# A change to a kernel

A Trainium2 kernel in raw Bass. Each change is traced through the code before it is run; then its result is given, and at the end why.

## The inputs

From the reference program:

~~~python
D_MODEL = 1024
BATCH = 1
SEQ = 512
DEPTH = 1
DEC_BATCH = 1
DEC_SEQ = 64
PAST_LEN = 1024
CHUNK = 64
D_MIX = D_MODEL
D_POOL = D_MIX // 2
POOL_WINDOWS = (2, 4, 8, 16)
N_POOL_GROUPS = len(POOL_WINDOWS)
POOL_GROUP_W = D_POOL // N_POOL_GROUPS
POOL_HIST = max(POOL_WINDOWS) - 1
D_FOX = D_MIX - D_POOL
FOX_HEADS = 8
FOX_HEAD_DIM = D_FOX // FOX_HEADS
Q_BLOCK = 128
N_MEM = 256
MEM_HEADS = 4
MEM_HEAD_DIM = D_MODEL // MEM_HEADS
D_FF = ((8 * D_MODEL // 3 + 127) // 128) * 128
CONV_W = 3
D_IN = D_POOL + 3 * D_FOX + FOX_HEADS
FORGET_BIAS = 3.0
EPS = 1e-6
kernel_name = 'hybrid_pool_fox_stream_encoder_step'
_drawn_inputs = setup_inputs
def setup_inputs(seed: int = 0) -> dict:
    key = jax.random.key(seed)
    ks = jax.random.split(key, 32)
    f32 = jnp.float32
    nrm = lambda k, shape, s: jax.random.normal(k, shape, f32) * s
    inp = {
        'x_prompt': nrm(ks[0], (BATCH, SEQ, D_MODEL), 1.0),
        'x_sample': nrm(ks[1], (DEC_BATCH, DEC_SEQ, D_MODEL), 1.0),
        'cache_fox_k': nrm(ks[2], (DEPTH, DEC_BATCH, PAST_LEN, FOX_HEADS, FOX_HEAD_DIM), 1.0),
        'cache_fox_v': nrm(ks[3], (DEPTH, DEC_BATCH, PAST_LEN, FOX_HEADS, FOX_HEAD_DIM), 1.0),
        'cache_fox_logf': jax.nn.log_sigmoid(FORGET_BIAS + nrm(ks[4], (DEPTH, DEC_BATCH, PAST_LEN, FOX_HEADS), 1.0)),
        'state_pool': nrm(ks[5], (DEPTH, DEC_BATCH, POOL_HIST, D_POOL), 1.0),
        'state_ffn_conv': nrm(ks[6], (DEPTH, DEC_BATCH, CONV_W - 1, D_FF), 1.0),
        'cache_mem_k': nrm(ks[7], (DEPTH, DEC_BATCH, N_MEM, MEM_HEADS, MEM_HEAD_DIM), 1.0),
        'cache_mem_v': nrm(ks[8], (DEPTH, DEC_BATCH, N_MEM, MEM_HEADS, MEM_HEAD_DIM), 1.0),
        'mem_prompt': nrm(ks[9], (BATCH, N_MEM, D_MODEL), 1.0),
        'g_mix': 1.0 + nrm(ks[10], (DEPTH, D_MODEL), 0.05),
        'w_in': nrm(ks[11], (DEPTH, D_MODEL, D_IN), D_MODEL ** -0.5),
        'b_f': FORGET_BIAS + nrm(ks[12], (DEPTH, FOX_HEADS), 0.5),
        'w_pool': nrm(ks[13], (DEPTH, N_POOL_GROUPS, POOL_GROUP_W, POOL_GROUP_W), POOL_GROUP_W ** -0.5),
        'pool_scale': 1.0 + nrm(ks[14], (DEPTH, D_POOL), 0.1),
        'w_o': nrm(ks[15], (DEPTH, D_MIX, D_MODEL), D_MIX ** -0.5),
        'g_xq': 1.0 + nrm(ks[16], (DEPTH, D_MODEL), 0.05),
        'g_mkv': 1.0 + nrm(ks[17], (DEPTH, D_MODEL), 0.05),
        'w_mq': nrm(ks[18], (DEPTH, D_MODEL, D_MODEL), D_MODEL ** -0.5),
        'w_mk': nrm(ks[19], (DEPTH, D_MODEL, D_MODEL), D_MODEL ** -0.5),
        'w_mv': nrm(ks[20], (DEPTH, D_MODEL, D_MODEL), D_MODEL ** -0.5),
        'w_mo': nrm(ks[21], (DEPTH, D_MODEL, D_MODEL), D_MODEL ** -0.5),
        'g_ffn': 1.0 + nrm(ks[22], (DEPTH, D_MODEL), 0.05),
        'w_up': nrm(ks[23], (DEPTH, D_MODEL, 2 * D_FF), D_MODEL ** -0.5),
        'conv_w': nrm(ks[24], (DEPTH, CONV_W, D_FF), CONV_W ** -0.5),
        'conv_b': nrm(ks[25], (DEPTH, D_FF), 0.01),
        'w_down': nrm(ks[26], (DEPTH, D_FF, D_MODEL), D_FF ** -0.5),
        'g_final': 1.0 + nrm(ks[27], (D_MODEL,), 0.05),
    }
    return inp
def setup_inputs(seed=0):
    import zlib
    import numpy as np
    out = dict(_drawn_inputs(seed))
    spreads = {}
    factors = {'cache_fox_logf': 3.535, 'g_xq': 8.0, 'conv_b': 8.0}
    for name, (base, spread) in spreads.items():
        noise = np.random.default_rng([zlib.crc32(name.encode()), seed]).standard_normal(out[name].shape)
        drawn = base * np.exp(spread * noise) if base else spread * noise
        out[name] = __import__('jax').numpy.asarray(drawn.astype(out[name].dtype))
    for name, factor in factors.items():
        out[name] = (out[name] * factor).astype(out[name].dtype)
    return out
~~~

## The kernel

This version passes the check below. Parts that the changes do not touch are left out, as marked.

~~~python
from contextlib import ExitStack
import concourse.bass as bass
from concourse import mybir
from concourse.alu_op_type import AluOpType as ALU
ACT = mybir.ActivationFunctionType
F32 = mybir.dt.float32
F32R = mybir.dt.float32r
X = mybir.AxisListType.X
P = 128
EPS = 1e-6
MASKED = -1e30
DMA_SCRATCH = 3072
# ... lines 13 to 26 left out
def build(nc, a, o):
    TP, D = a["x_prompt"].shape[1:]
    TS = a["x_sample"].shape[1]
    T = TP + TS
    H = T // 2
    KT = D // P
# ... lines 33 to 39 left out
    MEM, MH, MD = a["cache_mem_k"].shape[2:]
    MT = MEM // P
# ... lines 42 to 49 left out
    assert sum(c[1] for c in CHUNKS) == NF
    W_V, W_QK, W_U, W_O, W_MK, W_MQ, W_MV, W_MO = 0, 4, 12, 16, 24, 32, 40, 48
    A_QK, A_U, A_POOL, A_O, A_MQ, A_MO = 0, 8, 12, 16, 24, 32
    W_UP, W_DOWN, A_UP, A_DOWN = [], [], [], []
    w_all, a_all = 56, 40
    for _, nf in CHUNKS:
# ... lines 56 to 76 left out
    with ctx:
# ... lines 78 to 80 left out
        at = {}
        here = [0]
        def place(name, shape, dtype=F32):
            size = 4
            for s in shape[1:]:
                size *= s
            at[name] = here[0]
            here[0] += (size + 31) // 32 * 32
            assert here[0] <= slab_bytes, (name, here[0], slab_bytes)
            return nc.alloc_sbuf_tensor_at(name, shape, dtype, offset=slab_at + at[name])
# ... lines 91 to 94 left out
        a_hi, a_lo = (x[:, 0:KT * T].rearrange("p (k t) -> p k t", k=KT) for x in flat_a)
        flat_b = [place(f"b_{s}", [P, KT * T + P - TS], F32R) for s in ("hi", "lo")]
        b_hi, b_lo = (x[:, 0:KT * T].rearrange("p (k t) -> p k t", k=KT) for x in flat_b)
        ident = place("ident", [P, P])
# ... lines 99 to 143 left out
        here[0] = at["decay_p"]
# ... lines 145 to 155 left out
        here[0] = at["prob_p"]
        v_out = place("v_out", [P, NT + 1, DFOX])
        z = place("z", [HEADS, T])
        z_abs = place("z_abs", [HEADS, T])
        z_min = place("z_min", [HEADS, T])
# ... lines 161 to 164 left out
        assert here[0] <= at["wf_raw"]
        here[0] = phase
        x_t = place("x_t", [P, KT, T])
        mem_at = here[0]
        mem_hi = place("mem_hi", [P, KT, MEM], F32R)
        mem_lo = place("mem_lo", [P, KT, MEM], F32R)
        here[0] = mem_at
        diff_hi = place("diff_hi", [P, 2, T], F32R)
        diff_lo = place("diff_lo", [P, 2, T], F32R)
        here[0] = at["mem_lo"] + 4 * KT * MEM
        gate_tok = place("gate_tok", [P, NT + 1, HEADS])
        assert here[0] <= at["k_new"]
        here[0] = at["decay_p"]
        sum_a = place("sum_a", [P, U_S + TS])
        sum_b = place("sum_b", [P, U_S + TS])
        diff = place("diff", [P, 2, T])
        pool_tok = place("pool_tok", [NHIST, 2, DPOOL])
        assert here[0] <= at["pt_hi"]
        here[0] = at["decay_p"]
        mem_squares = place("mem_squares", [P, MT, D])
        assert here[0] <= at["pool_tok"]
        here[0] = at["pt_hi"]
# ... lines 187 to 190 left out
        assert here[0] <= at["prob_s"]
        here[0] = at["prob_s"]
        x_again = place("x_again", [P, NT + 1, D])
        assert here[0] <= at["u_all"]
        here[0] = slab_bytes - 3 * 4 * T - 96
        gained = place("gained", [P, T])
# ... lines 197 to 202 stand in the diff
        mp = place("mp", [P, 2, 4, MEM])
        mpt_hi = place("mpt_hi", [P, MT, TP], F32R)
        mpt_lo = place("mpt_lo", [P, MT, TP], F32R)
        here[0] = mem_at + 2 * 4 * KT * MEM
        kv_tok = place("kv_tok", [P, MT, D])
        mk_hi = place("mk_hi", [P, 2, KT, MEM], F32R)
        mk_lo = place("mk_lo", [P, 2, KT, MEM], F32R)
        mv_hi = place("mv_hi", [P, 2, MT, D], F32R)
        mv_lo = place("mv_lo", [P, 2, MT, D], F32R)
        assert here[0] <= tail, (here[0], tail)
        here[0] = mem_at
# ... lines 214 to 216 left out
        up_b = place("up_b", [P, T])
# ... lines 218 to 220 left out
        hidden = place("hidden", [P, T])
# ... lines 222 to 226 left out
        ps = [ctx.enter_context(nc.psum_tensor(f"ps{n}", [P, 2, 512], F32)) for n in range(4)]
        ACC, SC, OB = ps[0:2], ps[2], ps[3]
# ... lines 229 to 270 left out
        kv_out, kv_free, kv_hi = sem("kv_out"), sem("kv_free"), sem("kv_hi")
        kv_lo, cached_lo = sem("kv_lo"), sem("cached_lo")
# ... lines 273 to 275 left out
        ms_done, ms_max, ms_exp, ms_prob = sem("ms_done"), sem("ms_max"), sem("ms_exp"), sem("ms_prob")
        mt_done, mt_hi, mt_ready = sem("mt_done"), sem("mt_hi"), sem("mt_ready")
        mo_done, mo_hi, mo_ready = sem("mo_done"), sem("mo_hi"), sem("mo_ready")
# ... lines 279 to 287 left out
        block = ctx.enter_context(nc.Block())
        def halves(acc):
            return acc[:, :, 0:H]
        def by_half(x):
            return x.rearrange("p (h t) -> p h t", h=2)
        def three(mm, out, w, x, first, last):
# ... lines 294 to 302 stand in the diff
                    for h in range(2):
                        mm = nc.tensor.matmul(acc[:, h, 0:H], w[slot][:, c], x[:, k, h * H:h * H + H],
                                              start=(k == 0 and w is w_hi and x is x_hi),
                                              stop=(k == total - 1 and w is w_lo))
            if feature_tiles[-1] == total - 1:
                mm.then_inc(weight_used, 1)
        def round_weights(eng, n, slot):
            eng.wait_ge(weight_landed[slot], (n // 2) * 16 + 16 if isinstance(n, int) else n * 8 + (16 - 8 * slot))
            if not isinstance(n, int) or n >= 2:
                eng.wait_ge(weight_used, n - 1)
            nc.scalar.activation(w_hi[slot][:], w_raw[slot][:], ACT.Copy).then_inc(weight_hi_ready, 1)
        def rest_of_weights(eng, n, slot):
            eng.wait_ge(weight_hi_ready, n + 1)
            nc.vector.tensor_tensor(w_lo[slot][:], w_raw[slot][:], w_hi[slot][:].bitcast(F32),
                                    ALU.subtract).then_inc(weight_lo_ready, 1)
        def minus(out, x, hi):
            return nc.vector.tensor_tensor(out, x, hi, ALU.subtract)
        def scaled_minus(out, x, scale, hi):
            return nc.vector.scalar_tensor_tensor(out, x, scale, hi, ALU.mult, ALU.subtract)
        def f32(x):
            return x.bitcast(F32)
# ... lines 324 to 368 left out
        U_ORDER = [3, 2, 1, 0]
# ... lines 370 to 381 left out
        def output_pieces(n):
            j, m = divmod(n, OUTPUTS)
            bank = OB[:, m % 2]
            k = GROUPS + j
            if m < 2:
                r = slice(m * DH, m * DH + DH)
                return [(lambda x, r=r: x[r, k, 0:TP], bank[r, :])]
            return [(lambda x, h=h: x[h * DH:h * DH + DH, k, TP:T],
                     bank[h * DH:h * DH + DH, h * DH:h * DH + TS]) for h in range(2)]
        def window(engine, g, after):
            src, end = u_all[:, g, :], U_S + TS
            for k in range(g + 1):
                dst, lo = (sum_a, sum_b)[k % 2], 2 ** (k + 1) - 1
                ins = engine.tensor_tensor(dst[:, lo:end], src[:, lo:end], src[:, lo - 2 ** k:end - 2 ** k], ALU.add)
# ... lines 396 to 403 left out
        def take_turns(eng, copy, w, which):
            for n in which:
# ... lines 406 to 410 left out
                if kind == "k":
                    r = P if m < NT else TS
                    ins = copy(k_tok[0:r, m, :], bank[0:r, :])
                elif kind == "u":
                    ins = copy(pool_tok[:, m, :], bank[0:NHIST, :])
                elif kind == "f":
                    for t in range(NT + 1):
                        r = P if t < NT else TS
                        ins = copy(gate_tok[0:r, t, :], bank[0:r, t * HEADS:t * HEADS + HEADS])
                elif kind == "x":
                    ins = copy(x_t[:, m, 0:TP], bank)
# ... lines 422 to 435 stand in the diff
        def _(sp):
            sp.dma_start(rows_in[0:KT, 0, :], a["g_mix"][0].rearrange("(k p) -> k p", p=P)).then_inc(g_mix_landed, 16)
            for t in (NT, 0, 1, 2, 3):
                x = a["x_prompt"][0, t * P:t * P + P, :] if t < NT else a["x_sample"][0]
                sp.dma_start(x_tok[0:x.shape[0], t, :], x).then_inc(x_landed[t], 16)
            sp.dma_start(rows_in[0:3 * NF, 1, :], a["conv_w"][0].rearrange("j (f p) -> (j f) p", p=P)).then_inc(more_rows_landed, 16)
# ... lines 442 to 444 left out
            def load(n, slot, source, shape=None):
                if not isinstance(n, int) or n >= 2:
                    sp.wait_ge(weight_lo_ready, n - 1)
                dst = w_raw[slot][:]
                if shape is not None:
                    dst = dst[:, 0:shape[0] * shape[1]].rearrange("p (k c) -> p k c", k=shape[0])
                sp.dma_start(dst, source).then_inc(weight_landed[slot], 16)
            v_cols = slice(DPOOL + 2 * DFOX, DPOOL + 3 * DFOX)
# ... lines 453 to 469 left out
            def by_columns(n0, w, k=KT, off=(0, P), step=2 * P, rounds=KT // 2):
                source = w.rearrange(cols_k, p=P)
                with sp.Fori(0, rounds) as i:
                    for c in range(2):
                        load(i * 2 + (n0 + c), c, source[:, :, bass.ds(i * step + off[c], P)], (k, P))
            def by_rows(n0, w, r0, rounds):
                with sp.Fori(0, rounds) as i:
# ... lines 477 to 494 left out
        def _(pool):
# ... lines 496 to 513 left out
            for x in flat_a + flat_b:
                nc.gpsimd.memset(f32(x[:, KT * T:]), 0.0).then_inc(consts_ready, 1)
# ... lines 516 to 581 left out
            pool.wait_ge(kv_out, 2)
# ... lines 583 to 586 left out
            pool.wait_ge(kv_out, 4)
            pool.dma_start(o["mem_v_prompt"][0, 0].rearrange("(t p) h d -> p t (h d)", p=P), kv_tok[:]).then_inc(stored, 16)
            pool.wait_ge(stored, 16 * 10)
            pool.wait_ge(kv_lo, 1)
            pool.dma_start(kv_tok[:], a["cache_mem_v"][0, 0].rearrange("(t p) h d -> p t (h d)", p=P)).then_inc(cv_landed, 16)
            for t in range(MT):
                pool.wait_ge(kv_hi, 2 + t)
                nc.gpsimd.tensor_tensor(mv_lo[:, 1, t, :], kv_tok[:, t, :], f32(mv_hi[:, 1, t, :]),
                                        ALU.subtract).then_inc(cached_lo, 1)
# ... lines 596 to 601 left out
        def _(act):
# ... lines 603 to 606 left out
            def copy(out, x, scale=1.0):
                return nc.scalar.activation(out, x, ACT.Copy, scale=scale)
# ... lines 609 to 619 left out
            copy(a_hi[:, :, TP:T], x_gained_s[:]).then_inc(hs_hi_ready, 1)
            round_weights(act, 0, 0)
            for k in range(KT):
# ... lines 623 to 625 left out
                copy(a_hi[:, k, 0:TP], (SC[:, 1], OB[:, 0])[k % 2], g_mix[:, k:k + 1]).then_inc(h_hi_ready, 1)
# ... lines 627 to 630 left out
            copy(wf_hi[:, :, 0:HEADS], wf_raw[:]).then_inc(wf_hi_ready, 1)
# ... lines 632 to 634 left out
            for t in (NT, 0, 1, 2, 3):
# ... lines 636 to 638 left out
                copy(v_out[0:r, t, :], bank).then_inc(v_copied, 1)
# ... lines 640 to 643 left out
            def finish_q(j):
                n, b, acc = W_QK + 2 * j, j % 2, ACC[0]
# ... lines 646 to 654 left out
            def finish_k(j):
                n, b, acc = W_QK + 2 * j + 1, j % 2, ACC[j == 0]
                act.wait_ge(weight_used, n + 1)
                copy(by_half(k_hi[:, b, :]), halves(acc))
                copy(by_half(k_new[:, j, :]), halves(acc)).then_inc(qk_hi_ready, 1)
# ... lines 660 to 663 left out
            for s in range(STEPS):
# ... lines 665 to 668 left out
                if e == 6 and j < PAIRS:
# ... lines 670 to 672 left out
                    copy(vc_hi[:], vc_raw[:]).then_inc(vc_hi_ready, 1)
# ... lines 674 to 686 left out
                for t in turns_of(s):
                    what = TURNS[t]
                    act.wait_ge(turn_done, t + 1)
                    if what[0] == "K":
                        if what[1] >= 1:
                            act.wait_ge(scores_done, ENTRIES * what[1])
                        copy(kc_hi[:, what[2] * 512:what[2] * 512 + 512], TB[t % 2]).then_inc(turn_hi_ready, 1)
                    else:
# ... lines 695 to 698 left out
                        copy(pt_hi[0:rows, t % 2, 0:width], TB[t % 2][0:rows, 0:width]).then_inc(turn_hi_ready, 1)
# ... lines 700 to 710 left out
            def pool_operand(n):
# ... lines 712 to 714 left out
                copy(diff_hi[:, n % 2, :], diff[:, n % 2, :]).then_inc(diff_hi_ready, 1)
            def pool_result(n):
                g = U_ORDER[n]
                act.wait_ge(pool_done, n + 1)
                copy(by_half(b_hi[:, g, :]), halves(ACC[n % 2]), pool_scale[:, g:g + 1]).then_inc(pool_hi_ready, 1)
# ... lines 720 to 723 left out
            copy(wp_hi[:], wp_raw[:]).then_inc(wp_hi_ready, 1)
# ... lines 725 to 740 left out
            for q in range(4):
                n = len(MISCS) - 4 + q
                act.wait_ge(misc_turned, n + 1)
                for c in range(2):
                    k = 2 * q + c
                    ins = copy(mem_hi[:, k, :], MISC[n % 4][:, c * MEM:c * MEM + MEM], g_mkv[:, k:k + 1])
                ins.then_inc(misc_taken[0], 1)
            def residual_steps(w0, first, sums):
                with act.Fori(0, KT // 2) as i:
                    for c in range(2):
                        k = i * 2 + c
                        round_weights(act, k + (w0 + 2), c)
                        act.wait_ge(gained_ready, k + (first + 1))
                        copy((a_hi if first == 0 else b_hi)[:, bass.ds(k, 1), :].rearrange("p k t -> p (k t)"),
                             gained[:]).then_inc(act_hi_ready, 1)
                        act.wait_ge(sum_ready, k + sums)
                        nc.scalar.activation(squares[:], x_t[:, bass.ds(k, 1), :].rearrange("p k t -> p (k t)"),
# ... lines 758 to 768 left out
            root(1, ACC[1])
            act.wait_ge(mem_stat_dve, 1)
            act.wait_ge(stored, 16 * 8)
            for t in range(MT):
                copy(kv_tok[:, t, :].rearrange("p (b c) -> p b c", b=2), (SC, OB)[t][:], stat[:, 20 + t:21 + t]).then_inc(kv_out, 1)
            with act.Fori(0, KT // 2) as i:
                for c in range(2):
                    k = i * 2 + c
                    round_weights(act, k + (W_MQ + 2), c)
                    act.wait_ge(acc_free, k + (A_MQ + 1))
                    copy(b_hi[:, bass.ds(k, 1), :].rearrange("p k t -> p (k t)"), gained[:], MSCALE).then_inc(mq_hi, 1)
            def memory_keys(s):
                for q in range(4):
# ... lines 782 to 788 stand in the diff
                                               bias=stat[0:r, 28 + q:29 + q], accum_out=stat[0:r, 32 + q:33 + q])
                ins.then_inc(ms_exp, 1)
            for k in range(KT):
                round_weights(act, W_MV + 2 + k, k % 2)
                if k in (0, 3):
                    memory_keys(k // 3)
                if k == 5:
                    exponentials_of(0)
            act.wait_ge(weight_used, W_MV + KT)
            for t in range(MT):
                bank = (SC, OB)[t]
                copy(kv_tok[:, t, :].rearrange("p (b c) -> p b c", b=2), bank[:], stat[:, 20 + t:21 + t]).then_inc(kv_out, 1)
            act.wait_ge(kv_out, 4)
            copy(mv_hi[:, 0], kv_tok[:]).then_inc(kv_hi, 1)
# ... lines 803 to 819 stand in the diff
            root(2, SC)
            nc.scalar.activation(stat[:, 60:61], stat[:, 61:62], ACT.Silu)
            for k, (f0, nf) in enumerate(CHUNKS):
                with act.Fori(0, nf) as i:
                    round_weights(act, i * 2 + (W_UP[k] + 2), 0)
                    act.wait_ge(gate_ready, i + (f0 + 1))
# ... lines 826 to 831 left out
                    copy(a_hi[:, bass.ds(i, 1), :].rearrange("p k t -> p (k t)"), hidden[:]).then_inc(hidden_hi, 1)
# ... lines 833 to 837 left out
            copy(conv_tok[:], MISC[0][0:4 * NF, 0:P]).then_inc(conv_tok_ready, 1)
# ... lines 839 to 847 left out
        def _(dve):
# ... lines 849 to 853 left out
            bank = OB[:, 1]
# ... lines 855 to 869 left out
            minus(a_lo[:, :, TP:T], x_gained_s[:], f32(a_hi[:, :, TP:T])).then_inc(hs_lo_ready, 1)
            rest_of_weights(dve, 0, 0)
            for k in range(KT):
# ... lines 873 to 875 left out
                scaled_minus(a_lo[:, k, 0:TP], (SC[:, 1], OB[:, 0])[k % 2], g_mix[:, k:k + 1],
                             f32(a_hi[:, k, 0:TP])).then_inc(h_lo_ready, 1)
# ... lines 878 to 880 left out
            minus(wf_lo[:, :, 0:HEADS], wf_raw[:], f32(wf_hi[:, :, 0:HEADS])).then_inc(wf_ready, 1)
            dve.wait_ge(consts_ready, 10)
            nc.vector.tensor_copy(ident_r[:], ident[:]).then_inc(masks_split, 1)
# ... lines 884 to 897 left out
            for n, t in enumerate((NT, 0, 1, 2, 3)):
                bank = (ACC[t // 2][:, t % 2] if t < NT else SC[0:TS, 0])
                lo, hi = (v_lo[:, t, :], v_hi[:, t, :]) if t < NT else (own_lo[:], own_hi[:])
                dve.wait_ge(v_copied, n + 1)
                minus(lo, bank, f32(hi)).then_inc(v_free, 1)
            dve.wait_ge(gate_done, 1)
            nc.vector.tensor_scalar(by_half(z[:]), OB[0:HEADS, :, 0:H], b_f[:], None, add).then_inc(gate_dve, 1)
# ... lines 905 to 910 left out
            nc.vector.tensor_copy(log_s[:, 0:PAST].rearrange("h (b t) -> h b t", b=2), SC[0:HEADS]).then_inc(gate_dve, 1)
            nc.vector.tensor_copy(log_s[:, PAST:KEYS], logf[:, TP:T]).then_inc(gate_dve, 1)
# ... lines 913 to 915 left out
            def finish_q(j):
                b, acc = j % 2, ACC[0]
# ... lines 918 to 924 left out
            def finish_k(j):
                b, acc = j % 2, ACC[j == 0]
                dve.wait_ge(qk_hi_ready, 2 * j + 2)
                minus(by_half(k_lo[:, b, :]), halves(acc), by_half(f32(k_hi[:, b, :]))).then_inc(acc_free, 1)
            def finish_u(n, slot):
                g, acc = U_ORDER[n], ACC[slot]
# ... lines 931 to 933 left out
                nc.vector.tensor_copy(u_all[:, g, U_S:U_S + TS], acc[:, 1, TP - H:H]).then_inc(acc_free, 1)
# ... lines 935 to 938 left out
            for s in range(STEPS):
# ... lines 940 to 971 left out
                if e == 7 and j < PAIRS:
                    dve.wait_ge(vc_hi_ready, j + 1)
                    minus(vc_lo[:], vc_raw[:], f32(vc_hi[:])).then_inc(vc_ready, 1)
# ... lines 975 to 980 left out
                for t in turns_of(s):
                    what = TURNS[t]
                    dve.wait_ge(turn_hi_ready, t + 1)
                    if what[0] == "K":
                        c = slice(what[2] * 512, what[2] * 512 + 512)
                        minus(kc_lo[:, c], TB[t % 2], f32(kc_hi[:, c])).then_inc(turn_ready, 1)
# ... lines 987 to 998 left out
            def mix(n):
                g = U_ORDER[n]
                w = 2 ** (g + 1)
                total, u, d = (sum_a, sum_b)[g % 2], u_all[:, g, :], diff[:, n % 2, :]
# ... lines 1003 to 1016 left out
            def mixed_low(n):
                dve.wait_ge(diff_hi_ready, n + 1)
                minus(diff_lo[:, n % 2, :], diff[:, n % 2, :], f32(diff_hi[:, n % 2, :])).then_inc(diff_lo_ready, 1)
# ... lines 1020 to 1029 left out
            minus(wp_lo[:], wp_raw[:], f32(wp_hi[:])).then_inc(wp_ready, 1)
# ... lines 1031 to 1057 left out
            def residual_steps(w0, first, gain, lo, hi):
                nc.vector.memset(square_sum[:], 0.0).then_inc(sum_ready, 1)
                with dve.Fori(0, KT // 2) as i:
                    for c in range(2):
                        k = i * 2 + c
                        rest_of_weights(dve, k + (w0 + 2), c)
                        dve.wait_ge(weight_used, k + (w0 + 1))
                        x = flat(x_t, k)
                        nc.vector.tensor_tensor(by_half(x), by_half(x), halves(ACC[c]), add).then_inc(acc_free, 1)
                        dve.wait_ge(acc_free, k + ((A_O if first == 0 else A_MO) + 1))
                        nc.vector.tensor_tensor(gained[:], x, gain[:, bass.ds(k, 1)].to_broadcast([P, T]),
                                                mult).then_inc(gained_ready, 1)
                        dve.wait_ge(act_hi_ready, k + (first + 1))
                        minus(flat(lo, k), gained[:], f32(flat(hi, k)))
                        dve.wait_ge(squared, k + (first + 1))
                        nc.vector.tensor_tensor(square_sum[:], square_sum[:], squares[:], add).then_inc(sum_ready, 1)
# ... lines 1074 to 1078 left out
            residual_steps(W_O, 0, g_xq, a_lo, a_hi)
# ... lines 1080 to 1086 left out
            with dve.Fori(0, KT // 2) as i:
                for c in range(2):
# ... lines 1089 to 1092 left out
                    nc.vector.tensor_tensor(by_half(gained[:]), halves(ACC[c]), by_half(inv_rms[:]), mult).then_inc(acc_free, 1)
                    dve.wait_ge(mq_hi, k + 1)
                    scaled_minus(flat(b_lo, k), gained[:], MSCALE, f32(flat(b_hi, k))).then_inc(mq_ready, 1)
            def memory_keys(s):
                for q in range(4):
                    dve.wait_ge(mk_hi_done, 4 * s + q + 1)
                    k = slice(2 * q, 2 * q + 2)
# ... lines 1100 to 1111 stand in the diff
                    ins = nc.vector.tensor_scalar(mp[0:r, s % 2, q, :], mp[0:r, s % 2, q, :],
                                                  stat[0:r, 36 + q:37 + q], None, mult)
                ins.then_inc(ms_prob, 1)
            for k in range(KT):
                rest_of_weights(dve, W_MV + 2 + k, k % 2)
                if k in (0, 3):
                    memory_keys(k // 3)
                if k == 5:
                    maxima(0)
                    normalise(0)
            dve.wait_ge(kv_hi, 1)
            minus(mv_lo[:, 0], kv_tok[:], f32(mv_hi[:, 0])).then_inc(kv_lo, 1)
# ... lines 1124 to 1140 stand in the diff
            root(2)
            dve.wait_ge(rms_ready, 2)
            for k, (f0, nf) in enumerate(CHUNKS):
                with dve.Fori(0, nf) as i:
                    f = i + f0
                    fc = bass.ds(f, 1)
                    rest_of_weights(dve, i * 2 + (W_UP[k] + 2), 0)
                    dve.wait_ge(weight_used, i * 2 + (W_UP[k] + 1))
                    acc = ACC[0]
                    nc.vector.tensor_tensor(gate[:, 2:2 + H], acc[:, 0, 0:H], inv_rms[:, 0:H], mult)
                    nc.vector.tensor_tensor(gate[:, 2 + H:2 + TP], acc[:, 1, 0:TP - H], inv_rms[:, H:TP], mult)
                    nc.vector.tensor_tensor(gate[:, GAP + 2:TE], acc[:, 1, TP - H:H], inv_rms[:, TP:T], mult).then_inc(acc_free, 1)
# ... lines 1153 to 1166 left out
                    nc.vector.tensor_tensor(by_half(up_b[:]), halves(ACC[1]), by_half(inv_rms[:]), mult).then_inc(acc_free, 1)
# ... lines 1168 to 1170 left out
                    nc.vector.tensor_tensor(hidden[:, TP:T], silu[:, GAP:GAP + TS], up_b[:, TP:T], mult).then_inc(hidden_ready, 1)
                    dve.wait_ge(hidden_hi, f + 1)
                    minus(flat(a_lo, i), hidden[:], f32(flat(a_hi, i))).then_inc(hidden_free, 1)
                    rest_of_weights(dve, i * 2 + (W_UP[k] + 3), 1)
                def down(k_, n, c):
                    dve.wait_ge(weight_used, n + 1)
                    x = flat(x_t, k_)
                    nc.vector.tensor_tensor(by_half(x), by_half(x), halves(ACC[c]), add).then_inc(acc_free, 1)
# ... lines 1179 to 1195 left out
        def _(pe):
            mm, turn = nc.tensor.matmul, nc.tensor.transpose
# ... lines 1198 to 1200 left out
            turn(bank[:, 0:KT], rows_in[0:KT, 0, :], ident[0:KT, 0:KT]).then_inc(cols_turned, 1)
# ... lines 1202 to 1260 left out
            for s in range(STEPS):
# ... lines 1262 to 1318 left out
                if 0 <= g < N_ENTRIES:
# ... lines 1320 to 1333 left out
                    for c in range(n_k):
                        at_c = n_0 + c
                        for vx, px in ((0, pt_hi), (0, pt_lo), (1, pt_hi)):
                            if eg < 2 * NT:
                                v, pp = (v_hi, v_lo)[vx][:, c, feats], px[:, t % 2, c * P:c * P + P]
                            elif eg < ENTRIES - 1:
                                v, pp = (vc_hi, vc_lo)[vx][:, at_c, :], px[:, t % 2, c * P:c * P + P]
                            else:
                                v, pp = (own_hi, own_lo)[vx][:, feats], px[0:TS, t % 2, 0:P]
# ... lines 1343 to 1360 left out
            def misc_turn(n):
# ... lines 1362 to 1366 left out
                if kind == "k":
                    r = P if m < NT else TS
                    for j in range(PAIRS):
                        ins = turn(bank[0:r, j * P:j * P + P], k_new[:, j, m * P:m * P + r], ident[:])
                elif kind == "u":
                    end = (NHIST + TP, U_S + TS)[m]
                    for g in range(GROUPS):
                        ins = turn(bank[0:NHIST, g * P:g * P + P], u_all[:, g, end - NHIST:end], ident[:])
                elif kind == "f":
                    for t in range(NT + 1):
                        r = P if t < NT else TS
                        ins = turn(bank[0:r, t * HEADS:t * HEADS + HEADS], logf[:, t * P:t * P + r], ident[0:HEADS, 0:HEADS])
                elif kind == "x":
                    pe.wait_ge(misc_landed, 16 * (NT + 1))
                    for t in range(NT):
                        ins = turn(bank[:, t * P:t * P + P], x_again[:, t, m * P:m * P + P], ident[:])
                elif kind == "xs":
                    for k in range(KT):
                        ins = turn(bank[:, k * TS:k * TS + TS], x_again[0:TS, NT, k * P:k * P + P], ident[0:TS, 0:TS])
                else:
                    pe.wait_ge(mem_landed, 16)
                    for c in range(2):
                        for t in range(MT):
                            ins = turn(bank[:, c * MEM + t * P:c * MEM + t * P + P],
                                       mem_tok[:, t, (2 * m + c) * P:(2 * m + c) * P + P], ident[:])
# ... lines 1392 to 1398 left out
            pool_map(2)
            pool_map(3)
            for n in MIDDLE:
                misc_turn(n)
            def mean(n, value, bank):
                pe.wait_ge(sum_ready, value)
# ... lines 1405 to 1418 stand in the diff
                project(c, b_hi, b_lo, ACC[c], range(KT), KT)
                if c == 0:
                    for n in LATE:
                        misc_turn(n)
            project_all(W_O + 2, A_O + 2, b_hi, b_lo, rounds=KT // 2 - 1)
            def memory_tile(n, slot, k, first, last):
                pe.wait_ge(weight_lo_ready, n + 1)
                for t in range(MT):
                    for h in range(2):
                        for x, w in ((mem_hi, w_hi), (mem_lo, w_hi), (mem_hi, w_lo)):
                            ins = mm((SC, OB)[t][:, h], x[:, k, t * P:t * P + P], w[slot][:, h * 512:h * 512 + 512],
                                     start=(first and x is mem_hi and w is w_hi), stop=(last and w is w_lo))
# ... lines 1431 to 1435 left out
            mean(1, KT + 1, ACC[1])
            for k in range(KT // 2, KT):
                memory_tile(W_MK + k, k % 2, k, False, k == KT - 1)
            project_all(W_MQ, A_MQ, a_hi, a_lo, second=(root_done, 1))
            def memory_keys(s):
                pe.wait_ge(acc_free, A_MQ + KT)
                if s == 0:
                    pe.wait_ge(kv_out, 2)
# ... lines 1444 to 1446 left out
                for q in range(4):
                    for c in range(2):
                        for t in range(MT):
                            ins = turn(ACC[q // 2][:, q % 2, c * MEM + t * P:c * MEM + t * P + P],
                                       kv_tok[:, t, (2 * q + c) * P:(2 * q + c) * P + P], ident[:])
                    ins.then_inc(mk_turned, 1)
            def scores(s):
# ... lines 1454 to 1463 stand in the diff
            for k in range(KT):
                memory_tile(W_MV + k, k % 2, k, k == 0, k == KT - 1)
                if k in (0, 3):
                    memory_keys(k // 3)
                if k == 5:
# ... lines 1469 to 1515 stand in the diff
                for f in range(KT):
                    if c == 0:
                        pe.wait_ge(sum_ready, KT + 2 + f + 1)
                    project(c, b_hi, b_lo, ACC[c], [f], KT)
                if c == 0:
                    mean(2, 2 * KT + 2, SC)
            for k, (f0, nf) in enumerate(CHUNKS):
                project_all(W_UP[k] + 2 * (k == 0), A_UP[k] + 2 * (k == 0), b_hi, b_lo, rounds=nf - (k == 0))
                pe.wait_ge(hidden_free, f0 + nf)
                project_all(W_DOWN[k], A_DOWN[k], a_hi, a_lo, total=nf, ready=(hidden_free, f0 + nf + 1))
            turn(MISC[0][0:4 * NF, 0:P], a_last[:].rearrange("p s f -> p (s f)"), ident[:]).then_inc(conv_turned, 1)
            pe.wait_ge(acc_free, a_all)
            for t in range(NT + 1):
# ... lines 1529 to 1533 left out
                for k in range(KT):
                    ins = turn(final_bank(t)[0:r, k // 4, k % 4 * P:k % 4 * P + P], x_t[:, k, t * P:t * P + r], ident[:])
# ... lines 1536 to 1539 left out
def declare(nc, shapes):
    a = {n: nc.dram_tensor(f"in_{n}", shapes[n], F32, kind="ExternalInput").ap() for n in _INS}
    depth, batch, past, heads, dh = shapes['cache_fox_k']
    _, tp, d = shapes['x_prompt']
# ... lines 1544 to 1565 left out
~~~

## The check

Each version is built for the chip and then run in the instruction-level simulator with its race detector on. The run must end, and the outputs must be finite and agree with the reference within bounds. A version can fail by a data race, a semaphore race, a deadlock, NaN or inf, wrong values, a read of memory that it has not written, or a refusal by the build. The simulator fills memory that was never written with NaN and refuses most reads of bytes that still belong to an earlier tile.

## Change 1, to the kernel above

~~~diff
--- before.py
+++ after.py
@@ -197,6 +197,12 @@
         squares = place("squares", [P, T])
         square_sum = place("square_sum", [P, T])
         tail = at["gained"]
+        here[0] = at["gained"]
+        spt_hi = place("spt_hi", [P, MT, MH * TS], F32R)
+        assert here[0] <= at["squares"]
+        here[0] = at["squares"]
+        spt_lo = place("spt_lo", [P, MT, MH * TS], F32R)
+        assert here[0] <= at["square_sum"]
         here[0] = at["a_hi"]
         mem_tok = place("mem_tok", [P, MT, D])
         here[0] = mem_at
@@ -294,9 +300,9 @@
             mm(out, w[0], x[0], start=first, stop=False)
             mm(out, w[0], x[1], start=False, stop=False)
             return mm(out, w[1], x[0], start=False, stop=last)
-        def project(slot, x_hi, x_lo, acc, feature_tiles, total, ready=None):
+        def project(slot, x_hi, x_lo, acc, feature_tiles, total, ready=None, late=1):
             for k in feature_tiles:
-                if ready is not None and k == total - 1:
+                if ready is not None and k == total - late:
                     nc.tensor.wait_ge(*ready)
                 c = slice(k * P, k * P + P)
                 for w, x in ((w_hi, x_hi), (w_hi, x_lo), (w_lo, x_hi)):
@@ -422,14 +428,20 @@
                 else:
                     ins = copy(x_t[:, :, TP:T], bank.rearrange("p (k t) -> p k t", k=KT))
                 ins.then_inc(misc_taken[w], 1)
+        SAMPLE = MH - 1
+        def head_of(s):
+            return min(s, MH - 1)
         def memory_scores(s):
-            return (ACC[1], SC)[s % 2]
+            return (ACC[1], SC, ACC[0])[2 * s % 3]
         def memory_bank(m):
-            if m < MH:
-                return ACC[0][:]
-            return ACC[0][:, 0].rearrange("p (k t) -> p k t", k=KT)
+            return (ACC[1], SC, ACC[0])[(2 * m + 2) % 3]
+        def memory_result(m):
+            bank = memory_bank(m)
+            return bank[:, 0].rearrange("p (k t) -> p k t", k=KT) if m == SAMPLE else bank[:]
         def memory_output(x, m):
-            return x[:, 2 * m:2 * m + 2, 0:TP] if m < MH else x[:, :, TP:T]
+            return x[:, :, TP:T] if m == SAMPLE else x[:, 2 * head_of(m):2 * head_of(m) + 2, 0:TP]
+        def turned_probs(m):
+            return (spt_hi, spt_lo, MH * TS) if m == SAMPLE else (mpt_hi, mpt_lo, TP)
         def final_bank(t):
             return ps[(t + 1) % 4]
         @block.sync
@@ -782,7 +794,7 @@
                     act.wait_ge(mk_turned, 4 * s + q + 1)
                     copy(mk_hi[:, s, 2 * q:2 * q + 2, :], ACC[q // 2][:, q % 2].rearrange("p (k m) -> p k m", k=2)).then_inc(mk_hi_done, 1)
             def exponentials_of(s):
-                r = P if s < MH else TS
+                r = TS if s == SAMPLE else P
                 act.wait_ge(ms_max, s + 1)
                 for q in range(4):
                     ins = nc.scalar.activation(mp[0:r, s % 2, q, :], memory_scores(s)[0:r, q // 2, q % 2 * MEM:q % 2 * MEM + MEM], ACT.Exp,
@@ -803,17 +815,17 @@
             for s in range(MH + 1 + 2):
                 if 1 <= s <= MH:
                     exponentials_of(s)
+                if 1 <= s <= MH + 1:
+                    m = s - 1
+                    hi, _, w = turned_probs(m)
+                    act.wait_ge(mt_done, m + 1)
+                    copy(hi[:], OB[:, :, 0:w]).then_inc(mt_hi, 1)
                 if s >= 2:
                     m = s - 2
                     act.wait_ge(mo_done, m + 1)
-                    copy(memory_output(a_hi, m), memory_bank(m)).then_inc(mo_hi, 1)
-                if 1 <= s <= MH + 1:
-                    m = s - 1
-                    w = TP if m < MH else MH * TS
-                    act.wait_ge(mt_done, m + 1)
-                    copy(mpt_hi[:, :, 0:w], OB[:, :, 0:w]).then_inc(mt_hi, 1)
-                if s in (3, 4):
-                    t = s - 3
+                    copy(memory_output(a_hi, m), memory_result(m)).then_inc(mo_hi, 1)
+                if s in (2, 3):
+                    t = s - 2
                     act.wait_ge(cv_landed, 16)
                     copy(mv_hi[:, 1, t, :], kv_tok[:, t, :]).then_inc(kv_hi, 1)
             residual_steps(W_MO, KT, KT + 2)
@@ -1100,12 +1112,12 @@
                     minus(mk_lo[:, s, k, :], ACC[q // 2][:, q % 2].rearrange("p (k m) -> p k m", k=2),
                           f32(mk_hi[:, s, k, :])).then_inc(mk_ready, 1)
             def maxima(s):
-                r = P if s < MH else TS
+                r = TS if s == SAMPLE else P
                 dve.wait_ge(ms_done, s + 1)
                 after(nc.vector.tensor_reduce(stat[0:r, 24:28], memory_scores(s)[0:r].rearrange("p b (q m) -> p (b q) m", q=2), X, ALU.max))
                 nc.vector.tensor_scalar(stat[0:r, 28:32], stat[0:r, 24:28], -1.0, None, mult).then_inc(ms_max, 1)
             def normalise(s):
-                r = P if s < MH else TS
+                r = TS if s == SAMPLE else P
                 dve.wait_ge(ms_exp, s + 1)
                 after(nc.vector.reciprocal(stat[0:r, 36:40], stat[0:r, 32:36]))
                 for q in range(4):
@@ -1124,17 +1136,17 @@
             for s in range(MH + 1 + 2):
                 if 1 <= s <= MH:
                     maxima(s)
+                if 1 <= s <= MH + 1:
+                    m = s - 1
+                    hi, lo, w = turned_probs(m)
+                    dve.wait_ge(mt_hi, m + 1)
+                    minus(lo[:], OB[:, :, 0:w], f32(hi[:])).then_inc(mt_ready, 1)
+                if 1 <= s <= MH:
+                    normalise(s)
                 if s >= 2:
                     m = s - 2
                     dve.wait_ge(mo_hi, m + 1)
-                    minus(memory_output(a_lo, m), memory_bank(m), f32(memory_output(a_hi, m))).then_inc(mo_ready, 1)
-                if 1 <= s <= MH + 1:
-                    m = s - 1
-                    w = TP if m < MH else MH * TS
-                    dve.wait_ge(mt_hi, m + 1)
-                    minus(mpt_lo[:, :, 0:w], OB[:, :, 0:w], f32(mpt_hi[:, :, 0:w])).then_inc(mt_ready, 1)
-                if 1 <= s <= MH:
-                    normalise(s)
+                    minus(memory_output(a_lo, m), memory_result(m), f32(memory_output(a_hi, m))).then_inc(mo_ready, 1)
             residual_steps(W_MO, KT, g_ffn, b_lo, b_hi)
             nc.vector.memset(gate[:, 0:2], 0.0)
             nc.vector.memset(hidden[:], 0.0).then_inc(hidden_free, 1)
@@ -1405,14 +1417,14 @@
                 for h in range(2):
                     ins = mm(bank[:, h, 0:H], mean_w[:], square_sum[:, h * H:h * H + H], start=True, stop=True)
                 ins.then_inc(mean_done, 1)
-            def project_all(w0, a0, x_hi, x_lo, total=KT, rounds=KT // 2, ready=None, second=None):
+            def project_all(w0, a0, x_hi, x_lo, total=KT, rounds=KT // 2, ready=None, late=1, second=None):
                 with pe.Fori(0, rounds) as i:
                     for c in range(2):
                         pe.wait_ge(weight_lo_ready, i * 2 + (w0 + c + 1))
                         pe.wait_ge(acc_free, i * 2 + (a0 + c - 1))
                         if c == 1 and second is not None:
                             pe.wait_ge(*second)
-                        project(c, x_hi, x_lo, ACC[c], range(total), total, ready)
+                        project(c, x_hi, x_lo, ACC[c], range(total), total, ready, late)
             pe.wait_ge(acc_free, A_O)
             for c in range(2):
                 pe.wait_ge(weight_lo_ready, W_O + c + 1)
@@ -1454,10 +1466,10 @@
                 for q in range(4):
                     out = memory_scores(s)[:, q // 2, q % 2 * MEM:q % 2 * MEM + MEM]
                     for f in range(2):
-                        k = 2 * (s if s < MH else q) + f
-                        col = k * T + (q * P if s < MH else TP)
+                        k = 2 * (q if s == SAMPLE else head_of(s)) + f
+                        col = k * T + (TP if s == SAMPLE else q * P)
                         for x, kk in ((0, mk_hi), (0, mk_lo), (1, mk_hi)):
-                            ins = mm(out, flat_b[x][:, col:col + P], kk[:, s // MH, k, :],
+                            ins = mm(out, flat_b[x][:, col:col + P], kk[:, int(s == SAMPLE), k, :],
                                      start=(f == 0 and x == 0 and kk is mk_hi), stop=(f == 1 and x == 1))
                 ins.then_inc(ms_done, 1)
             pe.wait_ge(kv_out, 2)
@@ -1469,47 +1481,54 @@
                     pe.wait_ge(mq_ready, KT)
                     pe.wait_ge(mk_ready, 8)
                     scores(0)
-            for s in range(MH + 1 + 2):
-                if 1 <= s <= MH:
-                    if s >= 2:
-                        pe.wait_ge(ms_exp, s - 1)
-                    if s == 1:
-                        pe.wait_ge(kv_out, 4)
-                    scores(s)
-                if s >= 2:
-                    m = s - 2
-                    pe.wait_ge(mt_ready, m + 1)
-                    if m < MH:
-                        pe.wait_ge(kv_lo, 1)
+            def memory_turn(m):
+                pe.wait_ge(ms_prob, m + 1)
+                if m >= 1:
+                    pe.wait_ge(mt_ready, m)
+                w, r = (TS, TS) if m == SAMPLE else (P, P)
+                for b in range(MT):
+                    for q in range(4):
+                        ins = turn(OB[:, b, q * w:q * w + w], mp[0:r, m % 2, q, b * P:b * P + P], ident[0:r, 0:r])
+                ins.then_inc(mt_done, 1)
+            def memory_values(m):
+                pe.wait_ge(mt_ready, m + 1)
+                if m == SAMPLE:
+                    pe.wait_ge(cached_lo, MT)
+                else:
+                    pe.wait_ge(kv_lo, 1)
+                if m < MH:
+                    pe.wait_ge(ms_exp, m + 2)
+                else:
+                    pe.wait_ge(mo_ready, m - 2)
+                hi, lo, _ = turned_probs(m)
+                for f in range(2 * MH if m == SAMPLE else 2):
+                    if m == SAMPLE:
+                        out, k = memory_bank(m)[:, 0, f * TS:f * TS + TS], f
+                        c = slice(f // 2 * TS, f // 2 * TS + TS)
                     else:
-                        pe.wait_ge(cached_lo, MT)
-                    if m >= 1:
-                        pe.wait_ge(mo_ready, m)
-                    for f in range(2 if m < MH else 2 * MH):
-                        if m < MH:
-                            out, c, k = ACC[0][:, f], slice(0, TP), 2 * m + f
-                        else:
-                            out, k = ACC[0][:, 0, f * TS:f * TS + TS], f
-                            c = slice(f // 2 * TS, f // 2 * TS + TS)
-                        for b in range(MT):
-                            for v, pp in ((mv_hi, mpt_hi), (mv_hi, mpt_lo), (mv_lo, mpt_hi)):
-                                ins = mm(out, v[:, m // MH, b, k * P:k * P + P], pp[:, b, c],
-                                         start=(b == 0 and v is mv_hi and pp is mpt_hi), stop=(b == MT - 1 and v is mv_lo))
-                    ins.then_inc(mo_done, 1)
-                if 1 <= s <= MH + 1:
-                    m = s - 1
-                    pe.wait_ge(ms_prob, m + 1)
-                    if m >= 1:
-                        pe.wait_ge(mt_ready, m)
+                        out, c, k = memory_bank(m)[:, f], slice(0, TP), 2 * head_of(m) + f
                     for b in range(MT):
-                        for q in range(4):
-                            if m < MH:
-                                ins = turn(OB[:, b, q * P:q * P + P], mp[:, m % 2, q, b * P:b * P + P], ident[:])
-                            else:
-                                ins = turn(OB[:, b, q * TS:q * TS + TS], mp[0:TS, m % 2, q, b * P:b * P + P], ident[0:TS, 0:TS])
-                    ins.then_inc(mt_done, 1)
-            pe.wait_ge(mo_ready, MH + 1)
-            project_all(W_MO, A_MO, a_hi, a_lo)
+                        for v, pp in ((mv_hi, hi), (mv_hi, lo), (mv_lo, hi)):
+                            ins = mm(out, v[:, int(m == SAMPLE), b, k * P:k * P + P], pp[:, b, c],
+                                     start=(b == 0 and v is mv_hi and pp is hi), stop=(b == MT - 1 and v is mv_lo))
+                ins.then_inc(mo_done, 1)
+            scores(1)
+            memory_turn(0)
+            for s in range(2, MH + 1):
+                if s == 2:
+                    pe.wait_ge(kv_out, 4)
+                elif s == 3:
+                    pe.wait_ge(ms_exp, 1)
+                else:
+                    pe.wait_ge(mo_ready, s - 3)
+                scores(s)
+                memory_values(s - 2)
+                memory_turn(s - 1)
+            memory_turn(MH)
+            memory_values(SAMPLE)
+            memory_values(MH)
+            pe.wait_ge(mo_ready, MH)
+            project_all(W_MO, A_MO, a_hi, a_lo, ready=(mo_ready, MH + 1), late=2)
             for c in range(2):
                 pe.wait_ge(weight_lo_ready, W_UP[0] + c + 1)
                 pe.wait_ge(acc_free, A_UP[0] + c - 1)
~~~

### Trace

1. Hunks in order.
   - Placement: `spt_hi`, `spt_lo` [128, 2, 256], 2048 bytes per partition, laid over `gained` and `squares`.
   - `project`, `project_all`: new argument `late`, moving the `ready` wait.
   - Helpers: the sample becomes index 3 and head 3 becomes index 4; score and result banks rotate over ACC[1], SC, ACC[0].
   - ACT: row counts; `mt_hi` copy moves before `mo_hi`; cached-value rounding moves to trips 2, 3.
   - DVE: row counts; order becomes maxima, probabilities low part, normalise, output low part.
   - PE: score columns; the loop becomes `memory_turn`, `memory_values` and an explicit sequence with regrouped waits on `kv_out`, `ms_exp`, `mo_ready`, `mt_ready`; then `project_all(W_MO...)` with `late=2`.

2. Placement. `gained` and `squares` hold 4*576 = 2304 bytes each; each new tile takes 2*256*4 = 2048. Both asserts hold. `spt_hi` is written by ACT at m = 3. The last earlier reader of `gained` is DVE's `scaled_minus(... gained[:] ...)`, which increments `mq_ready`; PE waits `mq_ready, KT` before `scores(0)`, and `mt_done` 4 lies later on PE. That orders the overwrite.

3. Bank tables by hand. `2*s % 3` for s = 0..4 gives 0, 2, 1, 0, 2: scores sit in ACC1, ACC0, SC, ACC1, ACC0. `(2*m+2) % 3` gives 2, 1, 0, 2, 1: results sit in ACC0, SC, ACC1, ACC0, SC. A result m uses the bank of scores m+1, so `pe.wait_ge(ms_exp, m + 2)` is the fitting wait for m = 0..3. For m = 4, SC was last used by result 1, and `mo_ready >= 2` covers its readers.

4. Score overwrites. scores(1) into ACC0: PE has passed `mk_ready, 8`, after the last key read of ACC0. scores(2) into SC: `kv_out, 4`. scores(3) into ACC1: `ms_exp, 1`. scores(4) into ACC0: `mo_ready, 1`, after result 0 was consumed. All the ACC and SC reuses have their waits.

5. Do the columns and rows match? For s = 3, k = 2q+f, col = k*576+512, keys index 1. The 128-column operand runs 64 columns past the sample part, which is the old sample form; at k = 7 it ends in the zeroed pad of `flat_b`. Rows r = 64 are used. For s = 4, head 3, keys index 0, col = k*576 + q*128. The output slice 6:8 is written by m = 4. Head coverage is 0, 1, 2, sample, 3.

6. Waits that went with the removed block. Old trip s = 1 had `if s == 1: pe.wait_ge(kv_out, 4)` before `scores(1)`, and the first transpose into OB came after it on PE. Now the code runs `scores(1)`, `memory_turn(0)`, and only then, at s == 2, `pe.wait_ge(kv_out, 4)`. What else protects OB at `memory_turn(0)`?

7. OB's contents at that moment: `memory_tile(W_MV + k, ...)` accumulates `(SC, OB)[t]`, so OB holds the prompt values for t = 1 after k = 7. ACT reads them in `copy(kv_tok[:, t, :]..., bank[:], ...)` with `.then_inc(kv_out, 1)`; the t = 1 read is the fourth increment, issued after `act.wait_ge(weight_used, W_MV + KT)`.

8. `memory_turn(0)` waits only `ms_prob >= 1`; `if m >= 1` skips `mt_ready`. `ms_prob` 1 comes from DVE's `normalise(0)`, inside its weight loop at k == 5. It needs `ms_exp` 1, from ACT's `exponentials_of(0)`, also at k == 5. Both precede ACT's reads of SC and OB in program order, so `ms_prob >= 1` says nothing about `kv_out`.

9. Could an indirect edge close it? `scores(1)` contains no wait: its body starts at `for q in range(4)` and every line is printed. The last PE wait in the weight loop is `weight_lo_ready` at W_MV+8. That is produced by rounding and subtraction of weight tile W_MV+7, which ACT rounds in its k = 5 trip; it again precedes the copies. The lines left out of PE's `memory_keys` run at k = 0 and k = 3, before the last value matmul, while ACT's third and fourth `kv_out` need `weight_used` at W_MV+8; a wait for them there could never be met. The `kv_out, 2` wait concerns the keys. Nothing orders ACT's read of OB before the transposes.

10. Timing does not supply an order. After the last value tile, PE has 24 score matmuls and then writes OB; ACT has a whole SC copy, [128, 1024], before its OB copy. The Trainium skill's PSUM page states that a TensorE write and a ScalarE read on one bank and quadrant at once raise a collision, and that the hardware does not stall for it. If the transposes land first, `kv_tok` would also hold turned probabilities.

11. Deadlock check. PE: sc1, turn0, sc2, val0, turn1, sc3, val1, turn2, sc4, val2, turn3, turn4, val3, val4. ACT trip 2: exp2 (needs sc2), mt1 (needs turn1), mo0 (needs val0), then the cache copy, which needs `cv_landed`. Pool's load needs `kv_lo` 1, given by DVE before its loop. DVE trip 2: max2, mt1, norm2, mo0. sc4 needs `mo_ready` 1, from that trip. Trip 4: exp4 gives `ms_exp` 5 and norm4 gives `ms_prob` 5; turn4 needs the latter and `mt_ready` 4, also trip 4. val4 needs `mt_ready` 5, trip 5, which follows turn4. No cycle appears.

12. Probability buffers. exp3 writes `mp[:, 1]` after ACT has passed `mt_done` 2, so turn1 is finished. mt2 overwrites `mpt_hi` after turn2, issued after val1; matmuls complete in program order as the skill's TensorE page says. mt3 goes to `spt_*`, and mt4 overwrites `mpt_*` after turn4, behind val2. These are ordered.

13. Tail. `mo_ready, MH` = 4 frees ACC0 and ACC1. `late=2` places `mo_ready, 5` at k = 6, the first feature tile written by result 4. Tiles 0..5 are complete at count 4.

14. Weighing: rotation, tiles and tail hold up. The unguarded access is `memory_turn(0)` writing OB against ACT's value copy out of OB, present on every build and met before anything later in this section. A detector that follows semaphore order should report a race between PE's transpose and ACT's read. Wrong values would be only the later symptom. The forecast is a data race on OB.

Verdict before the run: it fails with a data race (chance of passing: 4 in 100).

### Result

The version failed with a data race.

~~~text
PsumBankConflict: PSUM bank conflict (core 0): PE WRITE(ps3) and the earlier Activation READ(ps3) both use PSUM bank 6, partitions 0-31, and nothing orders them: the earlier instruction is Activation instruction #286 and engine PE is only synchronized with Activation instructions through #282.
Prior Instruction I-1312 : ACT Activation out=[dt.float32@kv_tok_144_set+1024:[[2048, 128], [1, 1024]]] in=[dt.float32@ps3_set:[[1024, 128], [1, 1024]], 0, dt.float32@stat_74_set+21:[[64, 128], [1, 1]], 0] func=ActivationFunctionType.Copy  update:S[kv_out]++1
Current Instruction I-5590 :  PE Matmult wait:S[ms_prob]>=1 out=[dt.float32@ps3_set:[[1024, 128], [1, 128]]] in=[dt.float32@ident_59_set:[[128, 128], [1, 128]], dt.float32@mp_141_set:[[2048, 128], [1, 128]]] start_tensor_calc=True stop_tensor_calc=True is_transpose=True tile_size=(128, 128) tile_position=(0, 0) 
~~~

## Trying a fix

Steps 6 to 9 found this fault. The earlier access, Activation #286, is the `kv_out` copy of `ps3`, which is OB; the PE Matmult with `ms_prob` >= 1 is the first transpose of `memory_turn(0)`. PE is ordered only through Activation #282, so the `kv_out, 4` wait must precede that turn.

~~~diff
--- before.py
+++ after.py
@@ -1514,4 +1514,5 @@
                 ins.then_inc(mo_done, 1)
             scores(1)
+            pe.wait_ge(kv_out, 4)
             memory_turn(0)
             for s in range(2, MH + 1):
~~~

With `kv_out` at 4, ACT has finished both value copies, so OB is free for the transposes. ACT's copies need only `weight_used` at W_MV + KT, which PE has already issued, so the new wait closes no cycle. The later wait at s == 2 becomes redundant but harmless. Bank rotation, probability buffers and the tail recount as ordered; the residual risk is a second fault hidden by the first, perhaps over left-out lines. Chance of passing: 90 in 100.

The patched version passed the check.

The run confirms that the added wait, placed after `scores(1)`, removes the race and brings no deadlock in the simulator; the patched version was not run on a chip. It cures the fault and gives up only the unsafe overlap of the first turn with ACT's copy. The wait kept at `s == 2` adds no order. "need only `weight_used`" is too narrow: the copies also stand behind ACT's earlier waits, such as that in `exponentials_of(0)`.

## Why change 1 failed

The rule that decides the case is on the Trainium skill's PSUM page: a TensorE write and a ScalarE read of one bank and quadrant must be kept apart by semaphore, because the hardware neither arbitrates nor stalls. Before the change, the wait in trip s = 1 stood ahead of `scores(1)` and so ahead of the first turn. A chip can be harmed: corrupted reads if the two overlap, or transposed probabilities copied into `kv_tok` if PE comes first (not run).

The trace in hindsight. Steps 6 to 9 decided it, and their finding holds: the failing run named the pair of accesses that they had singled out. Only the wording of step 8 goes too far: `ms_prob >= 1` does carry the first two `kv_out` increments, through `exponentials_of(0)`, but not the third and fourth, which are the ones that matter here; and `normalise(0)` runs on DVE, so it has no place in ACT's program order. The recount agrees: score banks ACC1, ACC0, SC, ACC1, ACC0; result banks ACC0, SC, ACC1, ACC0, SC; 4*2*3 = 24 score matmuls. Step 9 touches omitted lines of PE's `memory_keys` but excludes them by the hang that such a wait would cause. The patched version keeps the rotation, the `spt` tiles and `late=2`, and it passes the check in the simulator, though no run tested those hunks alone.

To carry over. When a wait moves with the buffer it names, list every bank or tile that the old wait also protected, here OB besides SC, and check that the first new write to each still follows that wait or another that orders it after the same reads.
